# A change to a kernel

A Trainium2 kernel in raw Bass. Each change is traced through the code before it is run; then its result is given, and at the end why.

## The inputs

From the reference program:

~~~python
D_MODEL = 1024
BATCH = 1
SEQ = 512
DEPTH = 2
HEAD_DIM = 64
ROPE_THETA = 10000.0
RMS_EPS = 1e-6
Q_BLOCK = 128
NEG_INF = -1e30
FORCE = 1e30
POOL_WINDOWS = (2, 4, 8, 16)
POOL_GROUPS = len(POOL_WINDOWS)
POOL_GROUP_DIM = D_MODEL // 16
POOL_DIM = POOL_GROUPS * POOL_GROUP_DIM
POOL_MAXW = max(POOL_WINDOWS)
NSA_HEADS = D_MODEL // 128
NSA_KV_GROUPS = 2
NSA_HPG = NSA_HEADS // NSA_KV_GROUPS
NSA_DIM = NSA_HEADS * HEAD_DIM
NSA_KV_DIM = NSA_KV_GROUPS * HEAD_DIM
CMP_BLOCK = 32
CMP_STRIDE = 16
CMP_HIDDEN = 256
SEL_BLOCK = 64
SEL_COUNT = 16
WINDOW = 512
MOBA_HEADS = 4
MOBA_DIM = MOBA_HEADS * HEAD_DIM
MOBA_BLOCK = 256
MOBA_TOPK = 3
D_FF = ((8 * D_MODEL + 3 * 256 - 1) // (3 * 256)) * 256
IN_SIZES = (POOL_DIM, NSA_DIM, 6 * NSA_KV_DIM, 3 * NSA_HEADS, 3 * MOBA_DIM, 3 * D_MODEL)
IN_COLS = sum(IN_SIZES)
kernel_name = "hybrid_pool_nsa_moba_block"
_drawn_inputs = setup_inputs
def setup_inputs(seed: int = 0) -> dict:
    key = jax.random.key(seed)
    ks = jax.random.split(key, 20)
    f32 = jnp.float32
    def nrm(k, shape, s):
        return jax.random.normal(k, shape, f32) * s
    return {
        "x": nrm(ks[0], (BATCH, SEQ, D_MODEL), 1.0),
        "attn_norm": 1.0 + nrm(ks[1], (DEPTH, D_MODEL), 0.05),
        "w_in": nrm(ks[2], (DEPTH, D_MODEL, IN_COLS), D_MODEL ** -0.5),
        "b_in": nrm(ks[3], (DEPTH, IN_COLS), 0.02),
        "pool_w": nrm(ks[4], (DEPTH, POOL_GROUPS, POOL_GROUP_DIM, POOL_GROUP_DIM), POOL_GROUP_DIM ** -0.5),
        "pool_scale": 1.0 + nrm(ks[5], (DEPTH, POOL_DIM), 0.05),
        "cmp_pos": nrm(ks[6], (DEPTH, 2, CMP_BLOCK, HEAD_DIM), 0.1),
        "cmp_w1": nrm(ks[7], (DEPTH, 2, CMP_BLOCK * HEAD_DIM, CMP_HIDDEN), (CMP_BLOCK * HEAD_DIM) ** -0.5),
        "cmp_b1": nrm(ks[8], (DEPTH, 2, CMP_HIDDEN), 0.02),
        "cmp_w2": nrm(ks[9], (DEPTH, 2, CMP_HIDDEN, HEAD_DIM), CMP_HIDDEN ** -0.5),
        "cmp_b2": nrm(ks[10], (DEPTH, 2, HEAD_DIM), 0.02),
        "w_br_pool": nrm(ks[11], (DEPTH, POOL_DIM, D_MODEL), POOL_DIM ** -0.5),
        "w_br_nsa": nrm(ks[12], (DEPTH, NSA_DIM, D_MODEL), NSA_DIM ** -0.5),
        "w_br_moba": nrm(ks[13], (DEPTH, MOBA_DIM, D_MODEL), MOBA_DIM ** -0.5),
        "w_out": nrm(ks[14], (DEPTH, D_MODEL, D_MODEL), D_MODEL ** -0.5),
        "ffn_norm": 1.0 + nrm(ks[15], (DEPTH, D_MODEL), 0.05),
        "w_gate": nrm(ks[16], (DEPTH, D_MODEL, D_FF), D_MODEL ** -0.5),
        "w_up": nrm(ks[17], (DEPTH, D_MODEL, D_FF), D_MODEL ** -0.5),
        "w_down": nrm(ks[18], (DEPTH, D_FF, D_MODEL), D_FF ** -0.5),
        "final_norm": 1.0 + nrm(ks[19], (D_MODEL,), 0.05),
    }
def setup_inputs(seed=0):
    import zlib
    import numpy as np
    out = dict(_drawn_inputs(seed))
    spreads = {}
    factors = {'cmp_pos': 2.688, 'cmp_b1': 8.0, 'cmp_b2': 7.329}
    for name, (base, spread) in spreads.items():
        noise = np.random.default_rng([zlib.crc32(name.encode()), seed]).standard_normal(out[name].shape)
        drawn = base * np.exp(spread * noise) if base else spread * noise
        out[name] = __import__('jax').numpy.asarray(drawn.astype(out[name].dtype))
    for name, factor in factors.items():
        out[name] = (out[name] * factor).astype(out[name].dtype)
    return out
~~~

## The kernel

This version passes the check below. Parts that the changes do not touch are left out, as marked.

~~~python
from contextlib import ExitStack
import concourse.bass as bass
from concourse import mybir
ALU = mybir.AluOpType
ACT = mybir.ActivationFunctionType
AX = mybir.AxisListType
F32 = mybir.dt.float32
F32R = mybir.dt.float32r
BF16 = mybir.dt.bfloat16
ds = bass.ds
P = 128
D = 1024
S = 512
LAYERS = 2
DK = D // P
QT = S // P
HD = 64
# ... lines 18 to 23 left out
NCMP = (S - 32) // CMP_STRIDE + 1
# ... lines 25 to 28 left out
RING = 4
C_F1, C_MIX, C_AT, C_BR, C_OUT, C_GU, C_DN, NCH = 0, 18, 30, 50, 58, 66, 110, 132
# ... lines 31 to 44 left out
K_ID, K_ONE, K_COS, K_SIN, K_CM0, K_CM1, K_INV, K_INVW, NK = 0, 128, 256, 768, 1280, 1408, 1536, 1568, 1570
POOL_SQ = 6
DVE_LINKS, POOL_LINKS = 58, 30
def trunk(nc, xT, weights, vectors, small, hidden_bias, consts, causal, final_norm, out):
    KB = 1024
    base = 16640
    at = {}
    def place(name, shape, dt, offset):
        at[name] = offset
        return nc.alloc_sbuf_tensor_at(name, shape, dt, offset=base + offset)
# ... lines 55 to 74 left out
    qs = place("qs", [P, 6, S], F32, 128 * KB)
    ks = place("ks", [P, 4, S], F32, 140 * KB)
    vs = place("vs", [P, QT, 4, P], F32, 148 * KB)
    o_all = qs
    pcT = place("pcT", [P, 2, S], F32, 112 * KB)
# ... lines 80 to 86 stand in the diff
    cmp_s = place("cmp_s", [P, QT, 8, NC_PAD], F32, 156 * KB)
    cmp_p = place("cmp_p", [P, QT, 8, NC_PAD], F32, 160 * KB)
# ... lines 89 to 93 left out
    vt = place("vt", [P, 2, S], F32, 180 * KB)
    hid = place("hid", [P, 3, 256], F32, 96 * KB)
# ... lines 96 to 104 stand in the diff
    f_s = place("f_s", [P, 2, S], F32, 172 * KB)
    f_u = place("f_u", [P, 2, S], F32, 176 * KB)
    f_a = place("f_a", [P, 2, S], F32, 180 * KB)
    rstd = place("rstd", [P, S], F32, 184 * KB)
# ... lines 109 to 114 stand in the diff
    ng_hi = place("ng_hi", [P, DK * NG], F32R, o); o += 4 * 192
    ng_lo = place("ng_lo", [P, DK * NG], F32R, o); o += 4 * 192
    k16 = place("k16", [P, 2, P], BF16, o); o += 512
    gt = place("gt", [P, QT, GT_W], F32, o); o += 4 * QT * GT_W
# ... lines 119 to 122 left out
    row_sum = place("row_sum", [P, 4, 3, QT], F32, o); o += 192
# ... lines 124 to 128 left out
    ident = kon[:, K_ID:K_ID + P]
    ones = kon[:, K_ONE:K_ONE + P]
    cos = kon[:, K_COS:K_COS + S]
    sin = kon[:, K_SIN:K_SIN + S]
    cm_neg = kon[:, K_CM0:K_CM0 + QT * NC_PAD].rearrange("p (q n) -> p q n", q=QT)
    cm_one = kon[:, K_CM1:K_CM1 + QT * NC_PAD].rearrange("p (q n) -> p q n", q=QT)
    assert o_end <= nc.sbuf_usable_end, o_end - nc.sbuf_usable_end
    with ExitStack() as ctx:
        def sem(name):
            return ctx.enter_context(nc.semaphore(name))
        bank = [ctx.enter_context(nc.psum_tensor(f"bank{b}", [P, S], F32)) for b in range(8)]
        const_in = sem("const_in")
# ... lines 141 to 195 left out
        cpt_done = sem("cpt_done")
# ... lines 197 to 203 stand in the diff
        at_scale = sem("at_scale")
# ... lines 205 to 207 left out
        at_pv = sem("at_pv")
# ... lines 209 to 233 left out
        class Chain:
# ... lines 235 to 244 left out
            def leave(self):
                base, k, n, step, first = self.outer
                assert self.k - k == step - first * step, (self.s, self.k - k)
# ... lines 248 to 250 left out
        def flat_rows(dram, i):
            return dram[ds(i, 1)].rearrange("a p n -> p (a n)")
        def settle(eng):
            eng.sem_inc(passed, 1)
        def flat(ap):
            return ap.rearrange("p a s -> p (a s)")
        block = ctx.enter_context(nc.Block())
        @block.sync
        def _(sp):
            sp.dma_start(x[:, 0:2, :], xT[:, 0:2, :]).then_inc(x_first, 16)
            with sp.Fori(0, LAYERS) as l:
                sp.wait_ge(h_ready, 16 * l + 1)
                sp.dma_start(vec[:], flat_rows(vectors, l)).then_inc(small_in, 16)
                def loads(first, n):
                    with sp.Fori(0, n // RING) as i:
                        for j in range(RING):
                            slot = (first + j) % RING
                            sp.wait_ge(w_used, NCH * l + RING * i + (first + j + 1))
                            sp.dma_start(w_raw[:, slot, :], flat_rows(weights, NCH * l + RING * i + (first + j))
                                         ).then_inc(raw_in[slot], 16)
                def stack_tokens(kv):
                    if kv == 0:
                        sp.wait_ge(roped, 11 * l + 1)
                    else:
                        sp.wait_ge(y_done, NLIN * l + 2)
                        sp.wait_ge(cb_ready, 2 * l + 1)
                    for g in range(2):
                        src = cmp_src[HD * g:HD * g + HD, kv, :]
                        sp.dma_start(cmp_x[0:HD, g, :], src).then_inc(cx_in, 16)
                        sp.dma_start(cmp_x[HD:P, g, 0:S - 1], src[:, 1:S]).then_inc(cx_in, 16)
                def load_one(c, i=None):
# ... lines 282 to 303 stand in the diff
                loads(16, 4)
                stack_tokens(1)
                loads(20, 4)
                loads(24, 8)
# ... lines 308 to 322 stand in the diff
                sp.wait_ge(fin_done, n + 1)
                sp.dma_start(out[:, n, :], x[:, n, :]).then_inc(stored, 16)
            sp.wait_ge(stored, 16 * DK)
        @block.tensor
        def _(pe):
            pe.sem_inc(w_used, RING)
            pe.sem_inc(ms_done, 1)
# ... lines 330 to 336 stand in the diff
                return nc.tensor.matmul(dst, top, lo, start=False, stop=last, skip_group_check=skip)
            def column_tile(slot, dst, hi, lo, k0=0, k1=DK, each=None):
                for k in range(k0, k1):
                    if each is not None:
                        each(k)
                    mm = split_product(dst, w_top[:, slot, k * P:k * P + P], w_rem[:, slot, k * P:k * P + P],
# ... lines 343 to 349 left out
            with pe.Fori(0, LAYERS) as l:
                def turn_v(n):
# ... lines 352 to 354 left out
                    for t in range(QT):
# ... lines 356 to 374 left out
                def hidden_chunk(c, kv, q):
                    pe.wait_ge(w_ready, NCH * l + c + 1)
                    for jj in range(4):
                        top, rem = (w[:, c % RING, jj * 256:jj * 256 + 256] for w in (w_top, w_rem))
                        hi, lo = (b[:, kv, 4 * q + jj, :] for b in (cmp_bhi, cmp_blo))
                        dst = bank[7 - kv][0:2 * NCMP, 0:256]
# ... lines 381 to 392 left out
                for m, kind in enumerate(MIX):
# ... lines 394 to 427 left out
                    if m == K_END + 2:
                        pe.wait_ge(kc_ready, l + 1)
                        pe.wait_ge(roped, 11 * l + 11)
                        for qt in range(QT):
                            for h in range(8):
                                half = HD * (h % 2)
# ... lines 434 to 438 left out
                def gate_steps(i, t):
                    j, k0 = t // 4, 2 * (t % 4)
                    c = C_AT + j
# ... lines 442 to 454 left out
                for g in range(2):
                    for a in range(4):
                        for m in range(2):
                            mm = nc.tensor.matmul(bank[6][32 * a:32 * a + NCMP, g * HD:g * HD + HD],
                                                  hidT[:, 1, (m * 2 + g) * NCMP:(m * 2 + g + 1) * NCMP],
                                                  sw[:, W_2V + m * HD:W_2V + m * HD + HD], start=m == 0, stop=m == 1)
                mm.then_inc(vc_done, 1)
                pe.wait_ge(cp_ready, l + 1)
                for quad in range(2):
                    for qt in range(QT):
                        mm = nc.tensor.transpose(
                            bank[5 - quad][:, qt * P:qt * P + P],
                            cmp_p[:, qt, 4 * quad:4 * quad + 4, :].rearrange("p h n -> p (h n)"), ident)
# ... lines 468 to 471 left out
                for pair in range(4):
                    half = HD * (pair % 2)
# ... lines 474 to 487 stand in the diff
                    pe.wait_ge(at_exp, 80 * l + 16 * i + (t + 1 + 2))
# ... lines 489 to 492 left out
                    mm.then_inc(at_t, 1)
# ... lines 494 to 499 stand in the diff
                            pe.wait_ge(at_o, 6 * l + i + 1)
                        if h == 3 and last:
                            pe.wait_ge(at_o, 6 * l + 6)
                    for kt in range(qt + 1):
                        mm = nc.tensor.matmul(bank[4 + h % 2][:, qt * HD:qt * HD + HD], pT[:, t % 2, kt, :],
                                              st_v[:, h // 2, kt, HD * (h % 2):HD * (h % 2) + HD],
                                              start=kt == 0, stop=kt == qt)
                    mm.then_inc(at_pv, 1)
                def pair_out(i, dst, branches):
                    pe.wait_ge(at_scale, 20 * l + 4 * i + (2 * branches[-1] + 2 + 2))
                    pe.wait_ge(at_o, 6 * l + i + 1)
                    for qt in range(QT):
                        for s in branches:
                            mm = nc.tensor.matmul(dst[:, qt * P:qt * P + P], o_row[:, s, qt, :], ident,
                                                  start=s == branches[0], stop=s == branches[-1])
                    mm.then_inc(ot_done, 1)
# ... lines 516 to 522 stand in the diff
                            pe.wait_ge(co_ready, l + 1)
                        turn_probs(i, t)
                        if t >= 1:
                            tile_out(i, t - 1, first, last)
                        elif not first:
                            tile_out(i - 1, 15)
                        if t == 2 and not first:
                            pair_out(i - 1, bank[5], (0, 1))
                        if t == 10 and last:
                            pair_out(i, bank[5], (0,))
                        if t >= GATE_AHEAD or not first:
                            gate_steps(i, t)
                scores(0, 0)
# ... lines 536 to 541 left out
                for n in range(DK):
# ... lines 543 to 546 left out
                    slot, b = (C_BR + n) % RING, 3 * (n % 2)
                    column_tile(slot, bank[b][:], abc_hi, abc_lo, 0, 2, each)
                    column_tile(slot, bank[b + 1][:], abc_hi, abc_lo, 2, 6, each)
                    column_tile(slot, bank[b + 2][:], abc_hi, abc_lo, 6, 8, each).then_inc(w_used, 1)
                def out_products(n, k0, k1):
                    slot = (C_OUT + n) % RING
                    for k in range(k0, k1):
                        if n == 0:
                            pe.wait_ge(m_ready, 8 * l + k + 1)
                        mm = split_product(bank[6 + n % 2][:], w_top[:, slot, k * P:k * P + P],
                                           w_rem[:, slot, k * P:k * P + P], mg_hi[:, k, :], mg_lo[:, k, :],
# ... lines 558 to 581 left out
                def down(slot, hi, lo, first, last):
                    for n in range(DK):
                        mm = split_product(bank[n][:], w_top[:, slot, n * P:n * P + P],
                                           w_rem[:, slot, n * P:n * P + P], hi, lo, first, last)
                        if last and n < DK - 1:
# ... lines 587 to 594 left out
                with pe.Fori(0, 4) as i:
                    for j in range(4):
                        pe.wait_ge(w_ready, NCH * l + 4 * i + (C_DN + 2 + j + 1))
                        pe.wait_ge(f_ready, FT * l + 4 * i + (2 + j + 1))
                        down((C_DN + 2 + j) % RING, flat(act_hi[:, ds(4 * i + (2 + j), 1), :]),
                             flat(act_lo[:, ds(4 * i + (2 + j), 1), :]), False, False)
# ... lines 601 to 607 left out
        def _(act):
# ... lines 609 to 615 stand in the diff
            act.wait_ge(x_first, 16)
            def root(count, b=7):
                act.wait_ge(ms_done, count)
                nc.scalar.activation(rstd[:], bank[b][:], ACT.Sqrt, bias=epsb[:, 0:1], scale=1.0 / D
                                     ).then_inc(std_done, 1)
            with act.Fori(0, LAYERS) as l:
                act_order = Chain(act, act_chain, l, 16)
                act.wait_ge(small_in, 16 * l + 16)
                def prep(c, i=None):
                    slot = c % RING
                    if i is None:
                        act.wait_ge(raw_in[slot], 16 * (NCH // RING) * l + 16 * (c // RING + 1))
                    else:
                        act.wait_ge(raw_in[slot], 16 * (NCH // RING) * l + 16 * i + 16 * (c // RING + 1))
                    nc.scalar.copy(w_top[:, slot, :], w_raw[:, slot, :]).then_inc(w_split_hi, 1)
                def norm_tile(k, norm):
# ... lines 632 to 636 left out
                    nc.scalar.copy(h_hi[:, k, :], tmp[:, k % 2, :]).then_inc(xg_done, 1)
# ... lines 638 to 642 left out
                prep(0)
                for k in range(DK):
                    if k == 2:
                        act.wait_ge(x_rest, 16)
# ... lines 647 to 654 stand in the diff
                def blocks_hi(kv):
                    act.wait_ge(cb_ready, 2 * l + kv + 1)
# ... lines 657 to 663 stand in the diff
                    act.wait_ge(lin_evac, NLIN * l + c + 1)
# ... lines 665 to 693 left out
                act.wait_ge(lin_evac, NLIN * l + 19)
# ... lines 695 to 700 stand in the diff
                    if m in (K_END + 1, V_END + 1):
# ... lines 702 to 715 left out
                                                 scale=vec[:, V_PS + t:V_PS + t + 1]).then_inc(a_ready, 1)
# ... lines 717 to 722 stand in the diff
                act.wait_ge(co_done, l + 1)
                for pair in range(4):
                    ins = nc.scalar.copy(o_cmp[:, pair, :], bank[2 + pair][:])
# ... lines 726 to 733 left out
                def turn(i, last):
                    for t in range(16):
                        if t % 2:
                            qt = t % 4
                            act.wait_ge(at_t, 80 * l + 16 * i + (t + 1 + 2))
                            act.wait_ge(at_pv, 80 * l + 16 * i + (t + 1))
                            nc.scalar.copy(pT[:, 1, 0:qt + 1, :],
                                           bank[3][:, 0:(qt + 1) * P].rearrange("p (a b) -> p a b", b=P)
                                           ).then_inc(at_ca, 1)
                        if t + 1 < 16:
                            exp_tile(i, t + 1)
# ... lines 745 to 750 stand in the diff
                            act.wait_ge(lin_evac, NLIN * l + RING * i + (19 + MIX_G + j + 1))
                            nc.scalar.activation(flat(gates[:, ds(RING * i + (MIX_G + j), 1), :]),
                                                 tmp[:, (19 + MIX_G + j) % 2, :], ACT.Tanh,
                                                 bias=gb[:, ds(RING * i + (MIX_G + j + 1), 1)], scale=0.5
                                                 ).then_inc(y_done, 1)
                exp_tile(0, 0)
                with act.Fori(0, 4) as i:
                    turn(i, False)
                turn(4, True)
                act.wait_ge(at_o, 6 * l + 7)
                for k in range(DK):
                    src = a_out[:, k, :] if k < 2 else o_all[:, k - 2, :]
                    nc.scalar.copy(abc_hi[:, k, :], src).then_inc(abc_h, 1)
# ... lines 764 to 766 left out
                for n in range(DK):
                    prep(C_BR + n + 2)
# ... lines 769 to 771 left out
                for n in range(DK):
                    prep(C_OUT + n + 2)
# ... lines 774 to 776 left out
                prep(C_GU + 2)
                root(2 * l + 3)
                def ffn_hi(i, s):
                    act.wait_ge(fa_ready, FT * l + 2 * i + (s + 1))
                    nc.scalar.copy(flat(act_hi[:, ds(2 * i + s, 1), :]), f_a[:, s, :]).then_inc(fa_hi, 1)
                with act.Fori(0, FT // 2) as i:
                    for j in range(4):
                        prep(C_GU + j + 3, i)
# ... lines 785 to 790 left out
                with act.Fori(0, 4) as i:
                    for j in range(4):
                        prep(C_DN + 3 + j, i)
                for f in range(19, FT):
                    prep(C_DN + f)
# ... lines 796 to 804 left out
        def _(dve):
# ... lines 806 to 811 left out
            nc.vector.memset(epsb[:], EPS).then_inc(eps_set, 1)
# ... lines 813 to 819 stand in the diff
            def reciprocal_root(count):
                dve.wait_ge(std_done, count)
                nc.vector.reciprocal(rstd[:], rstd[:]).then_inc(rstd_done, 1)
                dve.wait_ge(rstd_done, count)
                settle(dve)
            with dve.Fori(0, LAYERS) as l:
                order = Chain(dve, dve_chain, l, DVE_LINKS)
                dve.wait_ge(small_in, 16 * l + 16)
                def prep(c, i=None):
                    slot = c % RING
                    dve.wait_ge(w_split_hi, NCH * l + (c + 1) if i is None else NCH * l + 4 * i + (c + 1))
                    nc.vector.tensor_tensor(w_rem[:, slot, :], w_raw[:, slot, :], w_top[:, slot, :], ALU.subtract
                                            ).then_inc(w_ready, 1)
                def norm_tile(k, norm):
                    dve.wait_ge(xg_done, 16 * l + 8 * norm + k + 1)
                    nc.vector.tensor_tensor(h_lo[:, k, :], tmp[:, k % 2, :], h_hi[:, k, :], ALU.subtract
# ... lines 836 to 839 left out
                prep(0)
                for k in range(DK):
# ... lines 842 to 849 stand in the diff
                                        ).then_inc(gb_done, 1)
                dve.wait_ge(ng_w, l + 1)
                nc.vector.tensor_tensor(ng_lo[:], sw[:, W_NG:W_NG + DK * NG], ng_hi[:], ALU.subtract
                                        ).then_inc(ng_split, 1)
                reciprocal_root(2 * l + 1)
                def blocks_rest(kv):
                    dve.wait_ge(cb_hi, 2 * l + kv + 1)
                    nc.vector.tensor_tensor(cmp_blo[:, kv], cmp_b[:, kv], cmp_bhi[:, kv], ALU.subtract
                                            ).then_inc(cb_lo, 1)
                def store_v(n):
                    dve.wait_ge(vt_done, 4 * l + n + 1)
                    nc.vector.tensor_copy(vs[:, :, n, :], bank[4 + n % 2][:].rearrange("p (t f) -> p t f", t=QT)
                                          ).then_inc(v_ready, 1)
                def pool_difference(t):
                    dve.wait_ge(pool_sum, 2 * l + t + 1)
                    for half, total in ((0, pool_b), (1, pool_c)):
                        r = slice(HD * half, HD * half + HD)
                        order.link(nc.vector.tensor_tensor(
                            pool_d[r, t, 0:16], total[r, 16:32], kon[r, K_INV + 16 * t:K_INV + 16 * t + 16], ALU.mult))
                        nc.vector.tensor_tensor(pool_d[r, t, 0:16], pool_d[r, t, 0:16], pool_u[r, 16:32],
                                                ALU.subtract)
                        ins = nc.vector.scalar_tensor_tensor(
                            out=pool_d[r, t, 16:S], in0=total[r, 32:16 + S], scalar=kon[r, K_INVW + t:K_INVW + t + 1],
                            in1=pool_u[r, 32:16 + S], op0=ALU.mult, op1=ALU.subtract)
                    ins.then_inc(d_ready, 1)
                for c in range(18):
                    dve.wait_ge(w_used, NCH * l + c + 1 + RING)
# ... lines 877 to 883 stand in the diff
                    if c == 17:
# ... lines 885 to 891 left out
                def gate_tile(n, i=None):
# ... lines 893 to 896 left out
                    else:
                        j = n - MIX_G
                        b = 7 - j % 2
                        dve.wait_ge(w_used, NCH * l + RING * i + (C_AT + j + 1 + RING))
# ... lines 901 to 906 stand in the diff
                    dve.wait_ge(bias_in, 16 * l + 16)
# ... lines 908 to 924 left out
                for m, kind in enumerate(MIX):
                    prep(C_MIX + m + 2)
                    if m == 4:
                        blocks_rest(1)
                    if m == 3:
                        dve.wait_ge(ngt_done, l + 1)
                        nc.vector.tensor_scalar(gt[:, :, 0:NG],
                                                bank[6][:, 0:QT * NG].rearrange("p (q g) -> p q g", q=QT), 0.5, 0.5,
# ... lines 933 to 944 left out
                    if m == K_END + 3:
                        dve.wait_ge(cs_done, l + 1)
                        for odd in range(2):
                            order.link(nc.vector.tensor_tensor(
                                cmp_s[:, :, odd:8:2, :],
                                bank[5 - odd][:].rearrange("p (q h n) -> p q h n", q=QT, h=4),
                                cm_neg.unsqueeze(2).to_broadcast([P, QT, 4, NC_PAD]), ALU.add))
                        order.link(nc.vector.tensor_reduce(st_c[:, 0, :], s3, AX.X, ALU.max))
                        nc.vector.tensor_tensor(s3, s3, st_c[:, 0, :].unsqueeze(2).to_broadcast([P, 32, NC_PAD]),
                                                ALU.subtract).then_inc(cs_arg, 1)
                    if m == V_END:
                        dve.wait_ge(cs_exp, l + 1)
                        for qt in range(QT):
                            mask = cm_one[:, qt:qt + 1, :].to_broadcast([P, 8, NC_PAD])
                            ins = nc.vector.tensor_tensor(cmp_p[:, qt], cmp_p[:, qt], mask, ALU.mult)
# ... lines 960 to 963 left out
                        order.link(nc.vector.tensor_tensor(
                            st_c[:, 3, :].rearrange("p (q h) -> p q h", q=QT),
                            st_c[:, 2, :].rearrange("p (q h) -> p q h", q=QT),
                            gt[:, :, 0:NG].rearrange("p q (h b) -> p q h b", b=3)[:, :, :, 0], ALU.mult))
# ... lines 968 to 973 stand in the diff
                    for a in range(4):
                        r = slice(32 * a, 32 * a + NCMP)
                        ins = nc.vector.tensor_tensor(vcmp[r, g, HD * (a % 2):HD * (a % 2) + HD],
                                                      bank[6][r, g * HD:g * HD + HD], vec[r, V_CB2V:V_CB2V + HD],
                                                      ALU.add)
                ins.then_inc(vc_ready, 1)
                def max_tile(i, t):
                    n = (t % 4 + 1) * P
                    dve.wait_ge(at_s, 80 * l + 16 * i + (t + 1))
                    nc.vector.tensor_reduce(row_max[:, t % 2:t % 2 + 1], bank[t % 2][:, 0:n], AX.X, ALU.max, negate=True
                                            ).then_inc(at_max, 1)
                def scale_head(i, h):
                    dve.wait_ge(at_pv, 80 * l + 16 * i + (4 * h + 4 + 2))
                    total, inverse, scale = (row_sum[:, h, k, :] for k in range(3))
                    order.link(nc.vector.reciprocal(inverse, total))
                    col = 24 if isinstance(i, int) and i == 4 else 6 * i + (3 * (h % 2) + 1 + h // 2)
                    gate = gt[:, :, col:col + 1] if isinstance(col, int) else gt[:, :, ds(col, 1)]
                    order.link(nc.vector.tensor_tensor(scale.unsqueeze(2), inverse.unsqueeze(2), gate, ALU.mult))
                    half = HD * (h % 2)
                    nc.vector.tensor_tensor(
                        o_row[:, h // 2, :, half:half + HD],
                        bank[4 + h % 2][:, 0:QT * HD].rearrange("p (q f) -> p q f", q=QT),
                        scale.unsqueeze(2).to_broadcast([P, QT, HD]), ALU.mult).then_inc(at_scale, 1)
                def turn(i, first, last):
                    for t in range(16):
                        if t + 1 < 16:
                            max_tile(i, t + 1)
                        elif not last:
                            max_tile(i + 1, 0)
                        if t % 2 == 0:
                            qt = t % 4
                            dve.wait_ge(at_t, 80 * l + 16 * i + (t + 1 + 2))
                            dve.wait_ge(at_pv, 80 * l + 16 * i + (t + 1))
                            nc.vector.tensor_copy(pT[:, 0, 0:qt + 1, :],
                                                  bank[2][:, 0:(qt + 1) * P].rearrange("p (a b) -> p a b", b=P)
                                                  ).then_inc(at_cd, 1)
                        if t % 4 == 0:
                            if t > 0:
                                scale_head(i, t // 4 - 1)
                            elif not first:
                                scale_head(i - 1, 3)
                        if t == 3 and not first:
                            dve.wait_ge(ot_done, 6 * l + i)
                            if isinstance(i, int):
                                o, o_c = o_all[:, 3, :], o_cmp[:, 3, :]
                            else:
                                o, o_c = flat(o_all[:, ds(i - 1, 1), :]), flat(o_cmp[:, ds(i - 1, 1), :])
                            nc.vector.tensor_tensor(o, bank[5][:], o_c, ALU.add).then_inc(at_o, 1)
# ... lines 1022 to 1027 stand in the diff
                            gate_tile(MIX_G + t // 4, i)
                max_tile(0, 0)
                turn(0, True, False)
                with dve.Fori(1, 4) as i:
                    order.enter(i, 3, 8, first=1)
                    turn(i, False, False)
                    order.leave()
                turn(4, False, True)
# ... lines 1036 to 1038 left out
                for k in range(DK):
                    src = a_out[:, k, :] if k < 2 else o_all[:, k - 2, :]
                    dve.wait_ge(abc_h, 8 * l + k + 1)
                    nc.vector.tensor_tensor(abc_lo[:, k, :], src, abc_hi[:, k, :], ALU.subtract
                                            ).then_inc(abc_ready, 1)
                def merged_rest(n):
                    dve.wait_ge(br_hi, 8 * l + n + 1)
                    nc.vector.scalar_tensor_tensor(out=mg_lo[:, n, :], in0=br_m[:, n % 2, :], scalar=0.5,
                                                   in1=mg_hi[:, n, :], op0=ALU.mult, op1=ALU.subtract
                                                   ).then_inc(m_ready, 1)
                for n in range(DK):
                    prep(C_BR + n + 2)
# ... lines 1051 to 1061 left out
                for n in range(DK):
                    prep(C_OUT + n + 2)
# ... lines 1064 to 1069 left out
                prep(C_GU + 2)
                reciprocal_root(2 * l + 2)
                def ffn_rest(i, s):
                    dve.wait_ge(fa_hi, FT * l + 2 * i + (s + 1))
                    nc.vector.tensor_tensor(flat(act_lo[:, ds(2 * i + s, 1), :]), f_a[:, s, :],
                                            flat(act_hi[:, ds(2 * i + s, 1), :]), ALU.subtract).then_inc(f_ready, 1)
                with dve.Fori(0, FT // 2) as i:
                    for j in range(4):
# ... lines 1078 to 1080 left out
                        prep(C_GU + j + 3, i)
# ... lines 1082 to 1084 left out
                with dve.Fori(0, 4) as i:
                    for j in range(4):
                        prep(C_DN + 3 + j, i)
                for f in range(19, FT):
                    prep(C_DN + f)
# ... lines 1090 to 1097 left out
            for n in range(DK):
                nc.vector.scalar_tensor_tensor(out=x[:, n, :], in0=x[:, n, :], scalar=fn[:, n:n + 1], in1=rstd[:],
# ... lines 1100 to 1106 stand in the diff
                pool.wait_ge(ms_done, norm + 1)
                settle(pool)
                order.link(nc.gpsimd.memset(ssq[:], 0.0))
                for k in range(POOL_SQ):
# ... lines 1111 to 1114 left out
                    settle(pool)
            with pool.Fori(0, LAYERS) as l:
# ... lines 1117 to 1119 left out
                def blocks(kv):
                    pool.wait_ge(cx_in, 128 * l + 64 * kv + 64)
                    for b in range(2):
                        src = cmp_x[:, :, 16 * b:16 * b + 16 * NCMP].rearrange("p g (n r) -> p r g n", r=16)[:, 0:16:2]
                        pos = vec[:, V_POS + 16 * kv + 8 * b:V_POS + 16 * kv + 8 * b + 8]
                        ins = nc.gpsimd.tensor_tensor(
# ... lines 1126 to 1131 stand in the diff
                    if kind in ("kc", "k", "q"):
                        s = rope_n % 2
                        dst = {"kc": cmp_src, "k": ks, "q": qs}[kind][:, idx, :]
# ... lines 1135 to 1139 left out
                        nc.gpsimd.tensor_tensor(dst, r_m[:, 0, :], r_m[:, 1, :], ALU.add).then_inc(roped, 1)
# ... lines 1141 to 1143 left out
                    elif kind == "u":
# ... lines 1145 to 1149 left out
                        def window(dst, src, shift):
                            return nc.gpsimd.tensor_tensor(dst[:, 16:16 + S], src[:, 16:16 + S],
                                                           src[:, 16 - shift:16 + S - shift], ALU.add)
# ... lines 1153 to 1248 left out
def kernel(**inputs):
# ... lines 1250 to 1254 left out
    consts, causal = constants(np)
# ... lines 1256 to 1268 left out
~~~

## The check

Each version is built for the chip and then run in the instruction-level simulator with its race detector on. The run must end, and the outputs must be finite and agree with the reference within bounds. A version can fail by a data race, a semaphore race, a deadlock, NaN or inf, wrong values, a read of memory that it has not written, or a refusal by the build. The simulator fills memory that was never written with NaN and refuses most reads of bytes that still belong to an earlier tile.

## Change 1, to the kernel above

~~~diff
--- before.py
+++ after.py
@@ -80,7 +80,6 @@
     o_cmp = place("o_cmp", [P, 4, S], F32, 120 * KB)
     probs = place("probs", [P, 2, S], F32, 156 * KB)
     pT = place("pT", [P, 2, QT, P], F32, 160 * KB)
-    o_row = place("o_row", [P, 2, QT, P], F32, 180 * KB)
     pool_u = place("pool_u", [P, 16 + S], F32, 156 * KB)
     pool_b = place("pool_b", [P, 16 + S], F32, 156 * KB + 2112)
     pool_c = place("pool_c", [P, 16 + S], F32, 156 * KB + 4224)
@@ -96,9 +95,15 @@
     hidT = place("hidT", [P, 2, 2 * 2 * NCMP], F32, 99 * KB)
     cb1 = place("cb1", [P, 2, 256], F32, 102 * KB)
     ng_sig = place("ng_sig", [P, S], F32, 100 * KB)
-    st_q = place("st_q", [P, 2, S], F32, 168 * KB)
-    st_k = place("st_k", [P, 2, S], F32, 172 * KB)
-    st_v = place("st_v", [P, 2, QT, P], F32, 176 * KB)
+    st_q = place("st_q", [P, 2, S], F32R, 168 * KB)
+    st_kh = place("st_kh", [P, 2, S], F32R, 172 * KB)
+    st_k = place("st_k", [P, 2, S], F32, 176 * KB)
+    st_kl = place("st_kl", [P, 2, S], F32R, 176 * KB)
+    st_v = place("st_v", [P, 2, QT, P], F32, 180 * KB)
+    q_hi = place("q_hi", [P, S], F32R, 186 * KB)
+    st_q_bytes = place("st_q_bytes", [P, 2, S], F32, 168 * KB)
+    q_hi_bytes = place("q_hi_bytes", [P, S], F32, 186 * KB)
+    q_lo = place("q_lo", [P, 6, S], F32R, 128 * KB)
     br_t = place("br_t", [P, 6, S], F32, 168 * KB)
     br_m = place("br_m", [P, 2, S], F32, 180 * KB)
     f_g = place("f_g", [P, 2, S], F32, 168 * KB)
@@ -109,6 +114,7 @@
     ssq = place("ssq", [P, S], F32, 186 * KB)
     tmp = place("tmp", [P, 2, S], F32, 188 * KB)
     kon = place("kon", [P, NK], F32, 192 * KB)
+    o_row = place("o_row", [P, 2, QT, P], F32, 192 * KB + 4 * K_COS)
     o = 192 * KB + 4 * 1576
     vec = place("vec", [P, NV], F32, o); o += 4 * 168
     sw = place("sw", [P, NSW], F32, o); o += 4 * NSW
@@ -197,7 +203,14 @@
         cpt_ready = sem("cpt_ready")
         co_done = sem("co_done")
         co_ready = sem("co_ready")
-        staged = [sem(f"staged{s}") for s in range(2)]
+        trig_in = sem("trig_in")
+        q_rounded = sem("q_rounded")
+        q_split = sem("q_split")
+        k_rounded = sem("k_rounded")
+        k_ready = sem("k_ready")
+        staged_q = [sem(f"staged_q{s}") for s in range(2)]
+        staged_k = [sem(f"staged_k{s}") for s in range(2)]
+        staged_v = [sem(f"staged_v{s}") for s in range(2)]
         at_s = sem("at_s")
         at_max = sem("at_max")
         at_exp = sem("at_exp")
@@ -282,22 +295,41 @@
                     at_c = NCH * l + c if i is None else NCH * l + RING * i + c
                     sp.wait_ge(w_used, at_c + 1)
                     sp.dma_start(w_raw[:, c % RING, :], flat_rows(weights, at_c)).then_inc(raw_in[c % RING], 16)
-                def stage(s, q_src, kv_tile, heads):
-                    sp.dma_start(st_q[:, s, :], q_src).then_inc(staged[s], 16)
+                def stage_q(head):
+                    r = slice(HD * head, HD * head + HD)
+                    sp.dma_start(st_q_bytes[0:HD, head, :], q_hi_bytes[r, :]).then_inc(staged_q[head], 16)
+                    return r
+                def stage_q_lo(r, head, q_src):
+                    sp.dma_start(st_q_bytes[HD:P, head, :], q_src[r, :]).then_inc(staged_q[head], 16)
+                def stage_k(s, kv_tile, g):
+                    for half in range(2):
+                        sp.dma_start(st_k[HD * half:HD * half + HD, s, :], ks[HD * g:HD * g + HD, kv_tile, :]
+                                     ).then_inc(staged_k[s], 16)
+                def stage_v(s, kv_tile, heads):
                     for half, g in enumerate(heads):
-                        sp.dma_start(st_k[HD * half:HD * half + HD, s, :],
-                                     ks[HD * g:HD * g + HD, kv_tile, :]).then_inc(staged[s], 16)
                         sp.dma_start(st_v[:, s, :, HD * half:HD * half + HD],
-                                     vs[:, :, kv_tile, HD * g:HD * g + HD]).then_inc(staged[s], 16)
-                def turn(i, q_srcs, kv_tiles, heads):
-                    for j in range(RING):
-                        load_one(C_AT + RING + j, i)
-                        if j % 2:
-                            s = j // 2
-                            sp.wait_ge(at_pv, 80 * l + 16 * i + (8 * s + 8 + 2))
-                            stage(s, q_srcs[s], kv_tiles[s], heads)
+                                     vs[:, :, kv_tile, HD * g:HD * g + HD]).then_inc(staged_v[s], 16)
+                def turn(i, q_src, k_srcs, v_tiles, heads):
+                    load_one(C_AT + RING, i)
+                    sp.wait_ge(at_s, 80 * l + 16 * i + 8)
+                    stage_k(0, *k_srcs[0])
+                    load_one(C_AT + RING + 1, i)
+                    sp.wait_ge(at_pv, 80 * l + 16 * i + (8 + 2))
+                    stage_v(0, v_tiles[0], heads)
+                    sp.wait_ge(at_s, 80 * l + 16 * i + 12)
+                    settle(sp)
+                    sp.wait_ge(q_split, 6 * l + i + 2)
+                    stage_q_lo(stage_q(0), 0, q_src)
+                    load_one(C_AT + RING + 2, i)
+                    sp.wait_ge(at_s, 80 * l + 16 * i + 16)
+                    stage_q_lo(stage_q(1), 1, q_src)
+                    stage_k(1, *k_srcs[1])
+                    load_one(C_AT + RING + 3, i)
+                    sp.wait_ge(at_pv, 80 * l + 16 * i + (16 + 2))
+                    stage_v(1, v_tiles[1], heads)
                 loads(0, 4)
                 sp.dma_start(sw[:], flat_rows(small, l)).then_inc(sw_in, 16)
+                sp.dma_start(kon[:, K_COS:K_CM0], consts[:, K_COS:K_CM0]).then_inc(trig_in, 16)
                 loads(4, 12)
                 sp.dma_start(flat(cb1[:]), flat_rows(hidden_bias, l)).then_inc(bias_in, 16)
                 stack_tokens(0)
@@ -308,15 +340,26 @@
                 sp.wait_ge(roped, 11 * l + 11)
                 sp.wait_ge(v_ready, 4 * l + 4)
                 for s in range(2):
-                    stage(s, qs[:, 0, :], s, (0, 0))
+                    stage_k(s, s, 0)
+                    stage_v(s, s, (0, 0))
                 load_one(32)
+                sp.wait_ge(q_split, 6 * l + 1)
+                for head in range(2):
+                    stage_q_lo(stage_q(head), head, qs[:, 0, :])
                 load_one(33)
                 for g, turns in ((0, (0, 1)), (1, (1, 3))):
                     with sp.Fori(*turns) as i:
-                        q_src = flat(qs[:, ds(i + 1, 1), :])
-                        turn(i, (q_src, q_src), (0, 1), (g, g))
-                turn(3, (qs[:, 4, :], qs[:, 5, :]), (2, 3), (0, 1))
-                for c in range(50, 56):
+                        turn(i, flat(qs[:, ds(i + 1, 1), :]), ((0, g), (1, g)), (0, 1), (g, g))
+                turn(3, qs[:, 4, :], ((2, 0), (2, 1)), (2, 3), (0, 1))
+                for head in range(2):
+                    sp.wait_ge(at_s, 80 * l + 64 + 4 * head + 4)
+                    if head == 0:
+                        settle(sp)
+                        sp.wait_ge(q_split, 6 * l + 6)
+                    stage_q_lo(stage_q(head), head, qs[:, 5, :])
+                    stage_k(head, 3, head)
+                    load_one(C_AT + 5 * RING + head)
+                for c in range(C_AT + 5 * RING + 2, 56):
                     load_one(c)
                 loads(56, 76)
             for n in range(DK):
@@ -330,7 +373,7 @@
             pe.sem_inc(at_pv, 2)
             pe.sem_inc(at_t, 2)
             pe.wait_ge(eps_set, 6)
-            pe.wait_ge(const_in, 48)
+            pe.wait_ge(const_in, 64)
             def split_product(dst, top, rem, hi, lo, first, last, skip=False):
                 nc.tensor.matmul(dst, top, hi, start=first, stop=False, skip_group_check=skip)
                 nc.tensor.matmul(dst, rem, hi, start=False, stop=False, skip_group_check=skip)
@@ -474,14 +517,20 @@
                     mm = nc.tensor.matmul(bank[2 + pair][:], vcmp[half:half + HD, pair // 2, :],
                                           pcT[half:half + HD, pair // 2, :], start=True, stop=True)
                 mm.then_inc(co_done, 1)
-                def scores(i, t):
-                    s, half, qt = t // 8, HD * (t // 4 % 2), t % 4
-                    if t % 8 == 0:
-                        pe.wait_ge(staged[s], 400 * l + 80 * i + 80)
+                def scores(i, t, moba=False):
+                    h, qt = t // 4, t % 4
+                    head, slot = h % 2, h % 2 if moba else h // 2
+                    if qt == 0 and (h < 2 or moba):
+                        pe.wait_ge(staged_q[head], 192 * l + (32 * i + 32 if h < 2 else 192))
+                    if qt == 0 and (h % 2 == 0 or moba):
+                        pe.wait_ge(k_ready, 12 * l + (8 + h + 1 if moba else 2 * i + (h // 2 + 1)))
                     pe.wait_ge(at_exp, 80 * l + 16 * i + (t + 1))
                     n = (qt + 1) * P
-                    nc.tensor.matmul(bank[t % 2][:, 0:n], st_q[half:half + HD, s, qt * P:qt * P + P],
-                                     st_k[half:half + HD, s, 0:n], start=True, stop=False)
+                    cols = slice(qt * P, qt * P + P)
+                    nc.tensor.matmul(bank[t % 2][:, 0:n], st_q[:, head, cols], st_kh[:, slot, 0:n],
+                                     start=True, stop=False)
+                    nc.tensor.matmul(bank[t % 2][:, 0:n], st_q[0:HD, head, cols], st_kl[0:HD, slot, 0:n],
+                                     start=False, stop=False)
                     nc.tensor.matmul(bank[t % 2][:, qt * P:n], k16[:, 0, :], k16[:, 1, :],
                                      start=False, stop=True).then_inc(at_s, 1)
                 def turn_probs(i, t):
@@ -494,6 +543,8 @@
                 def tile_out(i, t, first=False, last=False):
                     h, qt = t // 4, t % 4
                     pe.wait_ge(at_ca if t % 2 else at_cd, 40 * l + 8 * i + (t // 2 + 2))
+                    if t % 8 == 0:
+                        pe.wait_ge(staged_v[t // 8], 160 * l + 32 * i + 32)
                     if qt == 0:
                         pe.wait_ge(at_scale, 20 * l + 4 * i + (h + 1))
                         if h == 1 and not first:
@@ -516,7 +567,7 @@
                 def attention_turn(i, first, last):
                     for t in range(16):
                         if t + 1 < 16:
-                            scores(i, t + 1)
+                            scores(i, t + 1, last)
                         elif not last:
                             scores(i + 1, 0)
                         if t == 0 and first:
@@ -609,7 +660,8 @@
             act.sem_inc(at_exp, 2)
             act.sem_inc(at_ca, 1)
             act.dma_start(probs[:, 0, 0:P], causal).then_inc(const_in, 16)
-            act.dma_start(kon[:], consts).then_inc(const_in, 16)
+            for cols in (slice(0, K_COS), slice(K_CM0, NK)):
+                act.dma_start(kon[:, cols], consts[:, cols]).then_inc(const_in, 16)
             act.dma_start(fn[:], final_norm).then_inc(const_in, 16)
             act.dma_start(x[:, 2:DK, :], xT[:, 2:DK, :]).then_inc(x_rest, 16)
             act.wait_ge(eps_set, 6)
@@ -647,8 +699,8 @@
                     norm_tile(k, 0)
                 prep(1)
                 squares(2 * l)
-                prep(2)
-                prep(3)
+                for c in (2, 3, 4):
+                    prep(c)
                 act.wait_ge(sw_in, 16 * l + 16)
                 nc.scalar.copy(ng_hi[:], sw[:, W_NG:W_NG + DK * NG]).then_inc(ng_w, 1)
                 root(2 * l + 2)
@@ -657,7 +709,7 @@
                     nc.scalar.copy(cmp_bhi[:, kv], cmp_b[:, kv]).then_inc(cb_hi, 1)
                 roped_n = 0
                 for c in range(18):
-                    if 1 <= c < 17:
+                    if 2 <= c < 17:
                         prep(c + 3)
                     kind, idx = F1[c][1], F1[c][2]
                     t_in, bias = tmp[:, c % 2, :], vec[:, V_B1N + c:V_B1N + c + 1]
@@ -695,6 +747,15 @@
                 act.wait_ge(gb_done, l + 1)
                 nc.scalar.activation(ng_sig[0:NG, :], tmp[0:NG, 0, :], ACT.Tanh, bias=gb[0:NG, 0:1], scale=0.5
                                      ).then_inc(y_done, 1)
+                def split_q_hi(pair, first=False):
+                    if not first:
+                        for head in range(2):
+                            act.wait_ge(staged_q[head], 192 * l + 32 * pair)
+                    src = qs[:, pair, :] if isinstance(pair, int) else flat(qs[:, ds(pair, 1), :])
+                    nc.scalar.copy(q_hi[:], src).then_inc(q_rounded, 1)
+                def split_k_hi(s, count):
+                    act.wait_ge(staged_k[s], 192 * l + count)
+                    nc.scalar.copy(st_kh[:, s, :], st_k[:, s, :]).then_inc(k_rounded, 1)
                 gate_n = 0
                 for m, kind in enumerate(MIX):
                     prep(C_MIX + m + 2)
@@ -717,6 +778,8 @@
                     if m == K_END + 4:
                         act.wait_ge(cs_arg, l + 1)
                         nc.scalar.activation(cmp_p[:], cmp_s[:], ACT.Exp).then_inc(cs_exp, 1)
+                        split_q_hi(0, first=True)
+                        split_k_hi(0, 32)
                 for quad in range(2):
                     act.wait_ge(cpt_done, 2 * l + quad + 1)
                     nc.scalar.copy(pcT[:, quad, :], bank[5 - quad][:]).then_inc(cpt_ready, 1)
@@ -745,6 +808,16 @@
                         elif not last:
                             exp_tile(i + 1, 0)
                         j = t // 4
+                        if t == 1:
+                            split_k_hi(1, 32 * i + 32)
+                        if t == 5 and not last:
+                            split_q_hi(i + 1)
+                        if t == 11 and not last:
+                            split_k_hi(0, 32 * i + 64)
+                        if t == 1 and last:
+                            split_q_hi(5)
+                        if t in (5, 9) and last:
+                            split_k_hi(t // 9, 192)
                         if t % 4 == 1:
                             prep(C_AT + j + 2, i)
                         if t % 4 == 3:
@@ -813,7 +886,7 @@
             nc.vector.memset(kcmp[:], 0.0).then_inc(eps_set, 1)
             nc.vector.memset(vcmp[:], 0.0).then_inc(eps_set, 1)
             nc.vector.memset(gt[:], 1.0).then_inc(eps_set, 1)
-            dve.wait_ge(const_in, 48)
+            dve.wait_ge(const_in, 64)
             nc.vector.tensor_copy(k16[:, 0, :], ident).then_inc(eps_set, 1)
             nc.vector.tensor_copy(k16[:, 1, :], probs[:, 0, 0:P]).then_inc(eps_set, 1)
             dve.wait_ge(eps_set, 6)
@@ -842,8 +915,8 @@
                     norm_tile(k, 0)
                 prep(1)
                 squares(2 * l)
-                prep(2)
-                prep(3)
+                for c in (2, 3, 4):
+                    prep(c)
                 nc.vector.tensor_scalar(qb[:, 0:6], vec[:, V_B1N + 6:V_B1N + 12], QSCALE, None, ALU.mult
                                         ).then_inc(qb_done, 1)
                 nc.vector.tensor_scalar(gb[:, 0:25], vec[:, V_BNG:V_BNG + 25], 0.5, None, ALU.mult
@@ -877,7 +950,7 @@
                     if c >= 2:
                         dve.wait_ge(y_done, NLIN * l + c - 1)
                     nc.vector.tensor_tensor(tmp[:, c % 2, :], bank[c % 4][:], rstd[:], ALU.mult).then_inc(lin_evac, 1)
-                    if 1 <= c < 17:
+                    if 2 <= c < 17:
                         prep(c + 3)
                     if c >= 15:
                         store_v(c - 15)
@@ -901,6 +974,17 @@
                         dve.wait_ge(y_done, NLIN * l + RING * i + (19 + n - 1))
                     nc.vector.tensor_tensor(tmp[:, (19 + n) % 2, :], bank[b][:], rstd[:], ALU.mult
                                             ).then_inc(lin_evac, 1)
+                def split_q_lo(pair):
+                    dve.wait_ge(q_rounded, 6 * l + pair + 1)
+                    at_pair = pair if isinstance(pair, int) else ds(pair, 1)
+                    src, dst = qs[:, at_pair, :], q_lo[:, at_pair, :]
+                    if not isinstance(pair, int):
+                        src, dst = flat(src), flat(dst)
+                    nc.vector.tensor_tensor(dst, src, q_hi[:], ALU.subtract).then_inc(q_split, 1)
+                def split_k_lo(s, count):
+                    dve.wait_ge(k_rounded, 12 * l + count)
+                    nc.vector.tensor_tensor(st_kl[0:HD, s, :], st_k[0:HD, s, :], st_kh[0:HD, s, :], ALU.subtract
+                                            ).then_inc(k_ready, 1)
                 def gelu(kv):
                     c = C_MIX + (V_END if kv else K_END)
                     dve.wait_ge(w_used, NCH * l + c + 1 + RING)
@@ -968,6 +1052,8 @@
                         nc.vector.tensor_tensor(p3, p3, st_c[:, 3, :].unsqueeze(2).to_broadcast([P, 32, NC_PAD]),
                                                 ALU.mult).then_inc(cp_ready, 1)
                         gelu(1)
+                        split_q_lo(0)
+                        split_k_lo(0, 1)
                 store_hidden(1)
                 dve.wait_ge(vc_done, l + 1)
                 for g in range(2):
@@ -1022,6 +1108,16 @@
                         if t == 11 and last:
                             dve.wait_ge(ot_done, 6 * l + 5)
                             nc.vector.tensor_copy(o_all[:, 4, :], bank[5][:]).then_inc(at_o, 1)
+                        if t == 1:
+                            split_k_lo(1, 2 * i + 2)
+                        if t == 5 and not last:
+                            split_q_lo(i + 1)
+                        if t == 11 and not last:
+                            split_k_lo(0, 2 * i + 3)
+                        if t == 1 and last:
+                            split_q_lo(5)
+                        if t in (5, 9) and last:
+                            split_k_lo(t // 9, 11 + t // 9)
                         if t % 4 == 2:
                             prep(C_AT + t // 4 + 2, i)
                         if t % 4 == 3:
@@ -1100,7 +1196,7 @@
                                                op0=ALU.mult, op1=ALU.mult).then_inc(fin_done, 1)
         @block.gpsimd
         def _(pool):
-            pool.wait_ge(const_in, 48)
+            pool.wait_ge(const_in, 64)
             pool.wait_ge(x_first, 16)
             pool.wait_ge(x_rest, 16)
             def squares(order, norm):
@@ -1126,6 +1222,7 @@
                             cmp_b[:, kv, 8 * b:8 * b + 8, :].rearrange("p j (g n) -> p j g n", g=2), src,
                             pos.unsqueeze(2).unsqueeze(3).to_broadcast([P, 8, 2, NCMP]), ALU.add)
                     ins.then_inc(cb_ready, 1)
+                pool.wait_ge(trig_in, 16 * l + 16)
                 rope_n = 0
                 for c in range(18):
                     kind, idx = F1[c][1], F1[c][2]
~~~

### Trace

1. Hunks in order.
- Placements: `o_row` moves from 180 KB to `192 * KB + 4 * K_COS`. `st_q` becomes F32R at 168 KB, `st_kh` is at 172, and `st_k`/`st_kl` share 176. `st_v` is at 180 and `q_hi` at 186. Byte aliases `st_q_bytes` and `q_hi_bytes` are added, and `q_lo` lies over `qs` at 128.
- Semaphores: `staged` is replaced by `trig_in`, `q_rounded`, `q_split`, `k_rounded`, `k_ready` and `staged_q/k/v`.
- SP: new staging functions and `turn`, a per-layer trig load, and new prologue and tail.
- PE: `const_in` 64, `scores` with two F32R products, `staged_v` in `tile_out`, and the moba flag.
- ACT: `kon` loaded in two pieces, `prep(4)` earlier, `split_q_hi`, `split_k_hi`.
- DVE: the same prep move, plus `split_q_lo`, `split_k_lo`.
- Pool: `const_in` 64, a `trig_in` wait.

2. Constants. `const_in` receives causal 16, two `kon` pieces 32 and `fn` 16, which makes 64. The printed waits on PE, DVE and Pool ask for 64. K_COS..K_CM0 is 1024 columns, 4096 bytes, exactly `o_row` (2·4·128·4). Pool reads cos/sin only in the rope loop, after `pool.wait_ge(trig_in, 16 * l + 16)`. Could `scale_head` write `o_row` while Pool still reads cos? PE waits `roped` 11l+11 before the compressed scores, and all 11 ropes (1 kc, 4 k, 6 q) are then done. `at_pv` comes later, so this closes. Layer 1's reload follows SP's `h_ready` wait 16l+1, after layer 0's `pair_out`.

3. `prep(4)` moved ahead of `root`. Slot 0 of `w_top` still holds chunk 0. Can ACT overwrite it? `raw_in[0]` for chunk 4 comes from a DMA issued after `w_used` ≥ 5. PE starts that semaphore at 4, so chunk 0 is used by then. DVE follows `w_split_hi`. A deadlock would need PE to demand `ng_split` or rstd before finishing chunk 0. The `rstd` multiply happens at evacuation on DVE, so chunk 0's product does not need it. PE's order around chunk 0 is left out.

4. Operands. ACT copies F32 to F32R, and DVE subtracts into F32R in SBUF, with all operands of `split_k_lo` starting at partition 0. The DMAs go through F32 names, so no dtype differs and SP may issue them; the Trainium skill's DMA page ("SWDGE vs HWDGE") restricts only casts to GpSimd. `st_kl` over `st_k`, and `q_lo` over `qs`, are elementwise at identical addresses: `tensor_tensor` with no shifted overlap. `st_kl` changes rows 0:64 only after ACT has read the slot (`k_rounded`).

5. Arithmetic. `st_q` holds q_hi in rows 0:64 and q_lo in 64:128, and `st_kh` holds k_hi twice. Product one is (q_hi+q_lo)·k_hi, product two is q_hi·k_lo from rows 0:64. Only lo·lo is lost. The first matmul has `start=True` over 0:n, and the next two accumulate inside those columns.

6. Sources. Turn i stages pair i+1: i=0 with g=0, i=1 and 2 with g=1, i=3 pair 4 with ks tile 2, g 0 and 1. The tail stages pair 5 with tile 3, g=head. In `scores(…, last)` slot = h%2: h=0,1 read (2,0),(2,1) and h=2,3 read (3,0),(3,1). `scores(4, 0)` issued from turn 3 uses moba False: slot 0, head 0, `k_ready` 2·4+1 = 9, the same as 8+0+1.

7. Counts per layer. `staged_q[head]` gets 32 per pair, 192 in all; turn i waits 32i+32, and h≥2 in moba waits 192. `staged_k[s]` gets 32 at the prologue, four turns to 160, tail to 192. ACT waits 32, then 32i+32 (slot 1) and 32i+64 (slot 0), then 192 twice. `k_rounded` runs 1; 2i+2 at t=1; 2i+3 at t=11; turn 4 gives 10, 11, 12. `k_ready` waits in turn 4 are 9, 10, 11, 12 for h=0..3. `q_split` reaches i+2 after t=5 of turn i, as SP waits, and 6 at t=1 of turn 4. `staged_v` totals 160. Every wait takes both outstanding DMAs of its semaphore, which the DMA page's warning about sharing requires.

8. Overwrites. `stage_k(0)` after `at_s` 16i+8: scores 0..7 are the last on slot 0. Head 0 of `st_q` is used at t 0..3 and 8..11, and its stage waits for 12; head 1 and K slot 1 wait for 16. In the tail, `at_s` 68 covers moba h=0 and 72 covers h=1. `stage_v(0)` waits `at_pv` 10, initial 2 plus eight tiles. `q_hi` is rewritten only after both `staged_q` ≥ 32·pair, which also follows DVE's read through `q_split`.

9. `q_lo` destroys q. Who still wants it? The compressed scores on PE for all heads end with `cs_done`, waited before `cs_arg`, before ACT rounds pair 0 and DVE subtracts. Later pairs are split later still. `o_all[i-1]` is written after `ot_done`, when pair i-1 is staged and its scores are done.

10. Deadlock in the loop, middle turn i=1. SP: load 38 needs chunk 34 (t=3); `at_s` 24; load 39 needs chunk 35 (t=7); `at_pv` 26 at t=8; `at_s` 28 at t=10; `q_split` 3 from DVE t=5. ACT t=5 needs `staged_q` 64, given at turn 0's end. ACT t=11 needs `staged_k[0]` 96, issued after score 7. PE asks `k_ready` 5 at t=15. ACT's prep of chunk 36 at t=9 was loaded in turn 0. In turn 4, PE asks `k_ready` 10 at t=3, supplied at DVE t=1; 11 at t=7, supplied at t=5; 12 at t=11, supplied at t=9. No cycle.

11. Deadlock in the prologue. ACT at `m == K_END + 4` now waits for `staged_k[0]`, which SP issues after `loads(24, 8)`, `roped` and `v_ready` 4. Chunk 31 needs chunk 27 used, that is m=9. ACT must have prepared m=9, done at iteration 7, so K_END ≥ 3 is required. Four K chunks must come first, so K_END is at least 3. `prep(C_MIX + m + 2)` stands at the head of the iteration, and `cs_exp` is incremented before the new wait. DVE waits `k_rounded` only at V_END, after its own preps. Whether a gate tile at m=8 or 9 needs a later ACT step depends on MIX, which is left out.

12. Shared bytes. `st_v` at 180..184 covers `vt`: SP waits `v_ready` 4l+4, after PE's `turn_v` reads. `br_m` there comes after attention. `q_hi` covers `ssq` exactly (186..188). ACT passed `ms_done` for norm 0 in `root` before writing it. The next memset of `ssq` is guarded in print only by `pool.wait_ge(ms_done, norm + 1)`, met early. It is safe if Pool's preceding work lies after attention. The Pool lines of the branch merge are left out, so this stays unsettled.

13. Weighing. No printed access fails: counts, sources and overwrites agree through the last turn. The riskiest new access with a printed closing is the in-place split of q, closed by `dve.wait_ge(cs_done, l + 1)`. The remaining risks are `ssq` under `q_hi` and the MIX order against ACT's new wait. The forecast is a pass.

Verdict before the run: it passes the check (chance of passing: 75 in 100).

### Result

The version read memory that it had not written, or went out of bounds.

~~~text
RuntimeError: Attempt to read data for sbuf tensor q_hi_bytes_97 (id: 54) accessed memory that's potentially conflicting with
  - q_hi_95 (line 54, 
~~~

## Trying a fix

The simulator refuses a read through `q_hi_bytes` of bytes whose owner is `q_hi`; 97, 95, id 54 and line 54 label tensors and the placing line, and the message is cut after that. ACT's `nc.scalar.copy(q_hi[:], src)` writes them, and SP's `stage_q` reads them under the second name that the change added. Step 4 counted such aliases as harmless. Two more reads have the same slip: SP reads `q_lo`'s bytes as `qs`, and PE reads as `st_q` what DMAs wrote as `st_q_bytes`. The repair needs every read under its writer's name, and this one does it without a DMA into F32R. So SP stages raw `qs` twice into `q_raw`, ACT rounds it into `st_q`, and DVE replaces rows 64:128 by the remainder. `st_k` under `st_kl` stays: DMAs rewrite it before its next read.

~~~diff
--- before.py
+++ after.py
@@ -101,8 +101,5 @@
     st_kl = place("st_kl", [P, 2, S], F32R, 176 * KB)
     st_v = place("st_v", [P, 2, QT, P], F32, 180 * KB)
-    q_hi = place("q_hi", [P, S], F32R, 186 * KB)
-    st_q_bytes = place("st_q_bytes", [P, 2, S], F32, 168 * KB)
-    q_hi_bytes = place("q_hi_bytes", [P, S], F32, 186 * KB)
-    q_lo = place("q_lo", [P, 6, S], F32R, 128 * KB)
+    q_raw = place("q_raw", [P, S], F32, 186 * KB)
     br_t = place("br_t", [P, 6, S], F32, 168 * KB)
     br_m = place("br_m", [P, 2, S], F32, 180 * KB)
@@ -296,10 +293,9 @@
                     sp.wait_ge(w_used, at_c + 1)
                     sp.dma_start(w_raw[:, c % RING, :], flat_rows(weights, at_c)).then_inc(raw_in[c % RING], 16)
-                def stage_q(head):
-                    r = slice(HD * head, HD * head + HD)
-                    sp.dma_start(st_q_bytes[0:HD, head, :], q_hi_bytes[r, :]).then_inc(staged_q[head], 16)
-                    return r
-                def stage_q_lo(r, head, q_src):
-                    sp.dma_start(st_q_bytes[HD:P, head, :], q_src[r, :]).then_inc(staged_q[head], 16)
+                def stage_q(head, pair, q_src):
+                    sp.wait_ge(q_split, 12 * l + 2 * pair + head)
+                    for half in range(2):
+                        sp.dma_start(q_raw[HD * half:HD * half + HD, :], q_src[HD * head:HD * head + HD, :]
+                                     ).then_inc(staged_q[head], 16)
                 def stage_k(s, kv_tile, g):
                     for half in range(2):
@@ -312,4 +308,5 @@
                 def turn(i, q_src, k_srcs, v_tiles, heads):
                     load_one(C_AT + RING, i)
+                    stage_q(0, i + 1, q_src)
                     sp.wait_ge(at_s, 80 * l + 16 * i + 8)
                     stage_k(0, *k_srcs[0])
@@ -317,11 +314,7 @@
                     sp.wait_ge(at_pv, 80 * l + 16 * i + (8 + 2))
                     stage_v(0, v_tiles[0], heads)
-                    sp.wait_ge(at_s, 80 * l + 16 * i + 12)
-                    settle(sp)
-                    sp.wait_ge(q_split, 6 * l + i + 2)
-                    stage_q_lo(stage_q(0), 0, q_src)
                     load_one(C_AT + RING + 2, i)
+                    stage_q(1, i + 1, q_src)
                     sp.wait_ge(at_s, 80 * l + 16 * i + 16)
-                    stage_q_lo(stage_q(1), 1, q_src)
                     stage_k(1, *k_srcs[1])
                     load_one(C_AT + RING + 3, i)
@@ -340,11 +333,10 @@
                 sp.wait_ge(roped, 11 * l + 11)
                 sp.wait_ge(v_ready, 4 * l + 4)
+                stage_q(0, 0, qs[:, 0, :])
                 for s in range(2):
                     stage_k(s, s, 0)
                     stage_v(s, s, (0, 0))
                 load_one(32)
-                sp.wait_ge(q_split, 6 * l + 1)
-                for head in range(2):
-                    stage_q_lo(stage_q(head), head, qs[:, 0, :])
+                stage_q(1, 0, qs[:, 0, :])
                 load_one(33)
                 for g, turns in ((0, (0, 1)), (1, (1, 3))):
@@ -353,9 +345,6 @@
                 turn(3, qs[:, 4, :], ((2, 0), (2, 1)), (2, 3), (0, 1))
                 for head in range(2):
+                    stage_q(head, 5, qs[:, 5, :])
                     sp.wait_ge(at_s, 80 * l + 64 + 4 * head + 4)
-                    if head == 0:
-                        settle(sp)
-                        sp.wait_ge(q_split, 6 * l + 6)
-                    stage_q_lo(stage_q(head), head, qs[:, 5, :])
                     stage_k(head, 3, head)
                     load_one(C_AT + 5 * RING + head)
@@ -522,5 +511,5 @@
                     head, slot = h % 2, h % 2 if moba else h // 2
                     if qt == 0 and (h < 2 or moba):
-                        pe.wait_ge(staged_q[head], 192 * l + (32 * i + 32 if h < 2 else 192))
+                        pe.wait_ge(q_split, 12 * l + 2 * i + (h + 1))
                     if qt == 0 and (h % 2 == 0 or moba):
                         pe.wait_ge(k_ready, 12 * l + (8 + h + 1 if moba else 2 * i + (h // 2 + 1)))
@@ -748,10 +737,9 @@
                 nc.scalar.activation(ng_sig[0:NG, :], tmp[0:NG, 0, :], ACT.Tanh, bias=gb[0:NG, 0:1], scale=0.5
                                      ).then_inc(y_done, 1)
-                def split_q_hi(pair, first=False):
-                    if not first:
-                        for head in range(2):
-                            act.wait_ge(staged_q[head], 192 * l + 32 * pair)
-                    src = qs[:, pair, :] if isinstance(pair, int) else flat(qs[:, ds(pair, 1), :])
-                    nc.scalar.copy(q_hi[:], src).then_inc(q_rounded, 1)
+                def split_q_hi(head, pair, scored=None):
+                    act.wait_ge(staged_q[head], 192 * l + 32 * pair + 32)
+                    if scored is not None:
+                        act.wait_ge(at_s, 80 * l + scored)
+                    nc.scalar.copy(st_q[:, head, :], q_raw[:]).then_inc(q_rounded, 1)
                 def split_k_hi(s, count):
                     act.wait_ge(staged_k[s], 192 * l + count)
@@ -779,5 +767,5 @@
                         act.wait_ge(cs_arg, l + 1)
                         nc.scalar.activation(cmp_p[:], cmp_s[:], ACT.Exp).then_inc(cs_exp, 1)
-                        split_q_hi(0, first=True)
+                        split_q_hi(0, 0)
                         split_k_hi(0, 32)
                 for quad in range(2):
@@ -811,11 +799,10 @@
                         if t == 1:
                             split_k_hi(1, 32 * i + 32)
-                        if t == 5 and not last:
-                            split_q_hi(i + 1)
+                        if t in (11, 15) and not last:
+                            split_q_hi(t // 15, i + 1, 16 * i + (t + 1))
                         if t == 11 and not last:
                             split_k_hi(0, 32 * i + 64)
-                        if t == 1 and last:
-                            split_q_hi(5)
                         if t in (5, 9) and last:
+                            split_q_hi(t // 9, 5, 64 + 4 * (t // 9) + 4)
                             split_k_hi(t // 9, 192)
                         if t % 4 == 1:
@@ -827,4 +814,5 @@
                                                  bias=gb[:, ds(RING * i + (MIX_G + j + 1), 1)], scale=0.5
                                                  ).then_inc(y_done, 1)
+                split_q_hi(1, 0)
                 exp_tile(0, 0)
                 with act.Fori(0, 4) as i:
@@ -975,11 +963,8 @@
                     nc.vector.tensor_tensor(tmp[:, (19 + n) % 2, :], bank[b][:], rstd[:], ALU.mult
                                             ).then_inc(lin_evac, 1)
-                def split_q_lo(pair):
-                    dve.wait_ge(q_rounded, 6 * l + pair + 1)
-                    at_pair = pair if isinstance(pair, int) else ds(pair, 1)
-                    src, dst = qs[:, at_pair, :], q_lo[:, at_pair, :]
-                    if not isinstance(pair, int):
-                        src, dst = flat(src), flat(dst)
-                    nc.vector.tensor_tensor(dst, src, q_hi[:], ALU.subtract).then_inc(q_split, 1)
+                def split_q_lo(head, pair):
+                    dve.wait_ge(q_rounded, 12 * l + 2 * pair + (head + 1))
+                    nc.vector.tensor_tensor(st_q[HD:P, head, :], q_raw[HD:P, :], st_q[HD:P, head, :], ALU.subtract
+                                            ).then_inc(q_split, 1)
                 def split_k_lo(s, count):
                     dve.wait_ge(k_rounded, 12 * l + count)
@@ -1053,5 +1038,5 @@
                                                 ALU.mult).then_inc(cp_ready, 1)
                         gelu(1)
-                        split_q_lo(0)
+                        split_q_lo(0, 0)
                         split_k_lo(0, 1)
                 store_hidden(1)
@@ -1111,11 +1096,10 @@
                         if t == 1:
                             split_k_lo(1, 2 * i + 2)
-                        if t == 5 and not last:
-                            split_q_lo(i + 1)
+                        if t in (11, 15) and not last:
+                            split_q_lo(t // 15, i + 1)
                         if t == 11 and not last:
                             split_k_lo(0, 2 * i + 3)
-                        if t == 1 and last:
-                            split_q_lo(5)
                         if t in (5, 9) and last:
+                            split_q_lo(t // 9, 5)
                             split_k_lo(t // 9, 11 + t // 9)
                         if t % 4 == 2:
@@ -1123,4 +1107,5 @@
                         if t % 4 == 3:
                             gate_tile(MIX_G + t // 4, i)
+                split_q_lo(1, 0)
                 max_tile(0, 0)
                 turn(0, True, False)
~~~

SP, ACT, DVE and PE now read `qs`, `q_raw` and `st_q` under their writers' names. `q_split` and `q_rounded` count 12 per layer, one per head. SP refills `q_raw` only after the previous subtraction, and ACT refills `st_q` only after that head's last score. The new risks are an order cycle and `q_raw` over `ssq`, whose next memset is likely behind attention. A fault in `st_kl` or `o_row` may also have been hidden. Chance of passing: 66 in 100.

The patched version passed the check.

The run confirms that the staged order holds without a race or a deadlock and that the values agree; the patched version was not run on a chip. It proves neither of the two further slips alone, nor that `st_q` had to avoid a DMA. The patch cures the refusal by moving the rounding behind the staging. It gives up the one split for both heads: `q_raw` makes head 1's staging wait for head 0's `q_split`.

## Why change 1 failed

The deciding rule comes from the check's text and the message, not from a skill page: written bytes belong to the tensor name that wrote them. Before the change SP filled `st_q` and PE read it under that one name, and `qs` was never split in place.

Semaphores did order the failing read, through `q_rounded` and `q_split`, and the Trainium skill's DMA page says a float32r source is read as float32. By the printed code only the checker objects to that read.

The trace in hindsight. Step 4 stopped short. "The DMAs go through F32 names, so no dtype differs" is true, but it tested the aliases for dtype only and never asked who writes `q_hi_bytes` under that name. Its remark that the DMA page restricts only casts to GpSimd is too narrow, since that page also ties accumulation to GpSimd; no DMA here accumulates. Searching the diff for each new `place` shows `q_hi_bytes` only read, `st_q_bytes` only written and `q_lo` only written.

Step 9 asked who still wants q, but missed that `stage_q_lo` reads the result through `qs` after the write through `q_lo`. Step 13's "No printed access fails" is therefore false. Its two remaining risks did not show in the patched version, which puts `q_raw` over `ssq` and keeps an ACT wait on staging at `m == K_END + 4`.

Step 10 also has a wrong number. In turn 1 ACT's `prep(C_AT + j + 2, i)` at t=9 has j=2 and takes chunk 38, not 36; chunk 36 is taken at t=1. Chunk 38 is loaded in turn 1 itself, once chunk 34 is used, so no cycle follows.

To carry over. When a change places several tensor names over the same bytes, list for each name its writer and its reader: under this simulator, for most reads, the latest write of the bytes that a read takes must have gone through that same tensor, even when the semaphores order the bytes. An earlier write through the name is not enough: `qs` had one, but `q_lo` wrote the bytes after it.
